# A change to a kernel

A Trainium2 kernel in raw Bass. Each change is traced through the code before it is run; then its result is given, and at the end why.

## The inputs

From the reference program:

~~~python
D_MODEL = 1024
BATCH = 1
SEQ = 256
DEPTH = 1
HEAD_DIM = 64
N_HEADS_MOBA = 8
N_HEADS_SB = 8
MOBA_WIDTH = N_HEADS_MOBA * HEAD_DIM
SB_WIDTH = N_HEADS_SB * HEAD_DIM
N_BRANCHES = 2
IN_WIDTH = 3 * MOBA_WIDTH + 3 * SB_WIDTH + N_BRANCHES * D_MODEL
MOBA_BLOCK = 256
MOBA_TOPK = 3
MOBA_Q_CHUNK = 16
SB_Q_BLOCK = 128
D_FF = 2816
CONV_WIDTH = 3
REL_BUCKETS = 32
REL_MAX_DIST = 128
NORM_EPS = 1e-6
NEG_INF = -1e30
DEPTH_2 = 2
GRID_W = 64
CTX_LEN = 256
EPS = 1e-6
A_WIDTH = D_MODEL // 2
A_CONV_W = 31
B_GROUPS = 4
B_WIDTH = D_MODEL // 2
B_GROUP_DIM = B_WIDTH // B_GROUPS
C_WIDTH = D_MODEL // 2
C_CONV_W = 3
N_Q_HEADS = (D_MODEL // 2) // HEAD_DIM
N_KV_HEADS = max(N_Q_HEADS // 4, 1)
Q_GROUP = N_Q_HEADS // N_KV_HEADS
ATT_WIDTH = N_Q_HEADS * HEAD_DIM
KV_WIDTH = N_KV_HEADS * HEAD_DIM
WINDOW = 128
BLOCK = 128
ROPE_BASE = 10000.0
NEG_INF_2 = -1e30
EVEN_IN = 3 * A_WIDTH + 2 * B_WIDTH
EVEN_MIX = A_WIDTH + B_WIDTH
ODD_MIX = C_WIDTH + ATT_WIDTH
def setup_inputs(seed=0):
    out = dict(first_inputs(seed))
    for name, value in second_inputs(seed + 1).items():
        if name != "x":
            out[name + "_2"] = value
    return out
def setup_inputs(seed=0):
    import zlib
    import numpy as np
    out = dict(_drawn_inputs(seed))
    spreads = {}
    factors = {'b_conv': 4.628,
     'ctx_2': 16.248,
     'c_ctx_2': 7.575,
     'e_norm_2': 8.0,
     'e_b_mod_2': 5.238,
     'e_a_conv_b_2': 8.0,
     'e_a_ln_g_2': 8.0,
     'e_a_ln_b_2': 8.0,
     'e_a_pw_b_2': 8.0,
     'o_norm_2': 7.673,
     'o_b_mod_2': 3.637,
     'o_sink_2': 8.0,
     'final_norm_2': 8.43}
    for name, (base, spread) in spreads.items():
        noise = np.random.default_rng([zlib.crc32(name.encode()), seed]).standard_normal(out[name].shape)
        drawn = base * np.exp(spread * noise) if base else spread * noise
        out[name] = __import__('jax').numpy.asarray(drawn.astype(out[name].dtype))
    for name, factor in factors.items():
        out[name] = (out[name] * factor).astype(out[name].dtype)
    return out
~~~

## The kernel

This version passes the check below. Parts that the changes do not touch are left out, as marked.

~~~python
import numpy as np
from contextlib import ExitStack
import concourse.bass as bass
from concourse import mybir
F32 = mybir.dt.float32
F32R = mybir.dt.float32r
BF16 = mybir.dt.bfloat16
ALU = mybir.AluOpType
ACT = mybir.ActivationFunctionType
AX_X = mybir.AxisListType.X
P = 128
T = 256
D = 1024
KT = D // P
# ... lines 15 to 19 left out
SPL = 3
EPS = 1e-6
NEG = -1e30
# ... lines 23 to 27 left out
LIN_EOUT = LIN_PW + 1
LIN_OIN = LIN_EOUT + 4
LIN_OOUT = LIN_OIN + 13
# ... lines 31 to 36 left out
LIN_OPEN = 1
# ... lines 38 to 49 left out
def stream_order():
# ... lines 51 to 65 left out
    for j in range(LIN_EIN, N_LIN):
        n = 2 if j == LIN_EOUT + 4 else int(j == LIN_EIN + 3 or LIN_EOUT < j < LIN_EOUT + 4 or LIN_OIN + 4 <= j < LIN_OIN + 8)
# ... lines 68 to 87 left out
C0 = {"ident": 0, "ones": 128}
# ... lines 89 to 94 left out
def build(nc, xs_d, cond_d, vec_d, rel_d, w_d, fw_d, c0_d, c1_d, c2_d, c3_d, diff_d, out_d):
    ctx = ExitStack()
    with ctx:
# ... lines 98 to 100 left out
        def sem(name):
            if name not in sems:
                sems[name] = ctx.enter_context(nc.semaphore(name))
            return sems[name]
        raw = sb("raw", [P, RAW, CHUNK])
        w_hi = sb("w_hi", [P, SPL, CHUNK], F32R)
        w_lo = sb("w_lo", [P, SPL, CHUNK], F32R)
# ... lines 108 to 122 left out
        arena = sb("arena", [P, 10496])
        att = sb("att", [P, 7 * 384])
        rstd = sb("rstd", [P, 2 * T])
        psum = ctx.enter_context(nc.psum_tensor("psum", [P, 8, 512], F32))
        bank = [psum[:, i, :] for i in range(4)]
        wide = psum[:, 4:8, :]
        proj = arena[:, 0:6144].rearrange("p (c n) -> p c n", n=512)
        gate = arena[:, 6144:10240]
        cond_ada = gate[:, 3072:4096]
        cond_row, ones_row = arena[0:1, 0:3 * D], arena[0:1, 3 * D:3 * D + P]
# ... lines 133 to 135 left out
        gain_sq = arena[:, 4096:6144].rearrange("p (k n) -> p k n", n=T)
        rstd2 = arena[:, 6144:6400]
# ... lines 138 to 140 left out
        w_first = arena[:, 4096:8192].rearrange("p (j n) -> p j n", n=CHUNK)
# ... lines 142 to 147 left out
        BLOCKS = (slice(0, 128), slice(128, 384))
        def exponents(p):
            return wide[:, 2 * (p % 2):2 * (p % 2) + 2, 0:384]
        mix = arena[:, 0:2048]
        mix2 = arena[:, 2048:3072]
        cv = arena[:, 3072:3584].rearrange("p (t n) -> p t n", n=T)
        cg = arena[:, 3584:4096].rearrange("p (t n) -> p t n", n=T)
        gain_rows = arena[:, 6400:7424].rearrange("p (k n) -> p k n", n=P)
# ... lines 156 to 166 left out
        u_pad = arena[:, 0:4 * 4 * UW].rearrange("p (t s b n) -> p t s b n", t=4, s=2, b=2)
        UDATA = (8, 7)
        b_val = arena[:, 2304:4352].rearrange("p (t n) -> p t n", n=512)
        sgate = arena[:, 4352:8448].rearrange("p (t n) -> p t n", n=512)
        conv = arena[:, 8448:10496].rearrange("p (t n) -> p t n", n=512)
        ln_tmp = arena[:, 0:2048].rearrange("p (t n) -> p t n", n=512)
        glu = arena[:, 4352:5376].rearrange("p (t n) -> p t n", n=512)
        y_b = b_val
        four = [att[:, 512 * n:512 * (n + 1)] for n in range(4)]
        diffs = [att[:, 1024 + 2 * UW * n:1024 + 2 * UW * (n + 1)].rearrange("p (s n) -> p s n", s=2) for n in range(2)]
        tap_sum = att[:, 2304:2364]
        both_taps = [att[:, 1600 + T * n:1600 + T * (n + 1)].rearrange("p (s n) -> p s n", s=2) for n in range(2)]
        q_raw = arena[:, 0:1024]
        q_rot = arena[:, 1024:2048].rearrange("p (t n) -> p t n", n=T)
        k_all = arena[:, 2048:2560]
        k_raw = arena[:, 2560:2816]
        v_tok = arena[:, 3072:3584].rearrange("p (t n) -> p t n", n=P)
        rot_tmp = arena[:, 3584:4608]
# ... lines 185 to 190 stand in the diff
        w_prob = [[att[:, 1024 * n + 512 * b:1024 * n + 512 * (b + 1)] for b in range(2)] for n in range(2)]
        w_pt = [[consts[:, 1024 * n + 512 * b:1024 * n + 512 * (b + 1)] for b in range(2)] for n in range(2)]
        ident16, band16, past16 = mask16[:, 0:P], mask16[:, P:3 * P], mask16[:, P:2 * P]
        def col(name, i):
            return vec[:, bass.ds(VEC[name] + i, 1)]
        def modc(m, t, v=0):
            return modv[:, mod_col(m, t, v):mod_col(m, t, v) + 1]
        def shift_col(base, k, v=0):
            step = 2 if base == ADA_SH_M else 1
            return modc(base + step * (k // 2), k % 2, v)
        def u_rows(t, parity, m, n=T // 2):
            return u_pad[:, t, :, parity, m:m + n]
        def conv_half(t, parity):
            return conv[:, t, T * parity:T * (parity + 1)].rearrange("p (s n) -> p s n", s=2)
        def by_parity(tile, parity):
            return tile.rearrange("p (s n b) -> p b s n", s=2, b=2)[:, parity]
        def halves(b):
            return b[:, 0:T], b[:, T:2 * T]
        def four_of(g, s):
            return four[s + 2 if g == 3 else s]
        def four_bank(g, s):
            return wide[:, s, :] if g % 2 else bank[2 * s]
        def y_b_bank(g):
            return wide[:, 2, :] if g % 2 else bank[1]
# ... lines 215 to 238 left out
        def eout_k(i, t, s):
            return slice(s * T, (s + 1) * T), 2 * i + t
# ... lines 241 to 292 left out
        def _(act):
            me = Steps(act, "act_steps")
            act.dma_start(cond_row, bass.AP(cond_d.tensor, 0, [[0, 1], [1, 3 * D]])).then_inc(sem("cond_loaded"), 16)
            def split(j, slot=None, rslot=None, arrived=None):
                if isinstance(j, int):
                    if j >= N_LIN:
                        return
                    r = RAW_OF_LIN[j]
                    slot, rslot, arrived = j % SPL, r % RAW, 16 * (r // RAW + 1)
                act.wait_ge(sem(f"arrived{rslot}"), arrived)
                if not isinstance(j, int) or j >= SPL:
                    act.wait_ge(sem("lin_done"), LIN_OPEN + j - (SPL - 1))
                if j == AS_LOADED:
                    nc.scalar.copy(w_hi[:, slot, 0:D], raw[:, rslot, 0:D]).then_inc(sem("first_hi_half"), 1)
                    nc.scalar.copy(w_hi[:, slot, D:2 * D], raw[:, rslot, D:2 * D]).then_inc(sem("hi_done"), 1)
                    return
                nc.scalar.copy(w_hi[:, slot, :], raw[:, rslot, :]).then_inc(sem("hi_done"), 1)
# ... lines 310 to 320 left out
            def rstd_of(name):
# ... lines 322 to 326 left out
                nc.scalar.activation(out, out, ACT.Exp, scale=-0.5).then_inc(sem("rstd_ready"), 1)
# ... lines 328 to 356 left out
            for v in range(2):
                act.wait_ge(sem("cond_spread"), 4 + 2 * v)
                nc.scalar.copy(cond[:, v, :], wide[:, 2 * v:2 * v + 2, :].rearrange("p b n -> p (b n)")
# ... lines 360 to 364 left out
            def take_out(j):
                act.wait_ge(sem("lin_done"), LIN_OPEN + j + 1)
# ... lines 367 to 371 left out
            for j in range(1, LIN_GATE):
                split(j + 2)
                if j == 7:
                    act.wait_ge(sem("c0_loaded"), 16)
                    act.wait_ge(sem("c1_loaded"), 16)
                    nc.scalar.copy(ident16, c0[:, C0["ident"]:C0["ident"] + P]).then_inc(sem("mask16_set"), 1)
                    nc.scalar.copy(past16, past).then_inc(sem("mask16_set"), 1)
                take_out(j)
                if j == 2:
                    act.wait_ge(sem("bias_row"), 1)
                    nc.scalar.copy(urow, bank[3][0:8, 0:384]).then_inc(sem("bias_row_out"), 1)
# ... lines 383 to 396 left out
            def transposed_out(p):
# ... lines 398 to 400 left out
                nc.scalar.copy(pt, scores).then_inc(sem("pt_ready"), 1)
# ... lines 402 to 415 left out
            def attention_hi(p):
                act.wait_ge(sem("pv_stick"), p + 1)
                nc.scalar.copy(h_hi[:, p::4, T:2 * T], values.rearrange("p (a n) -> p a n", a=2)).then_inc(sem("att_hi"), 1)
            for h in range(NH):
# ... lines 420 to 434 left out
                act.wait_ge(sem("lin_done"), LIN_OPEN + j + 1)
                nc.scalar.copy(gate[:, 512 * h:512 * (h + 1)], bank[0]).then_inc(sem("gate_evac"), 1)
            act.wait_ge(sem("pv_moba"), 4)
            nc.scalar.copy(h_hi[:, 3, T:2 * T], values[:, 0:T]).then_inc(sem("att_hi"), 1)
            weights_out(3)
            act.wait_ge(sem("gate_evac"), NH)
            for n in range(2):
                if n:
                    split(LIN_BR + 2)
                for two in range(2):
                    g = gate[:, 2048 * two + 1024 * n:2048 * two + 1024 * (n + 1)]
                    nc.scalar.activation(g, g, ACT.Sigmoid).then_inc(sem("gates_ready"), 1)
                    if n == 0 and two == 0:
                        act.wait_ge(sem("pv_stick"), 4)
                        nc.scalar.copy(h_hi[:, 7, T:2 * T], values[:, T:2 * T]).then_inc(sem("att_hi"), 1)
# ... lines 450 to 458 left out
            for n in range(2):
                act.wait_ge(sem("mixed"), n + 1)
                nc.scalar.copy(h_hi[:, 4 * n:4 * n + 4, 0:T],
# ... lines 462 to 479 left out
            def value_part(c):
# ... lines 481 to 485 left out
                act.wait_ge(sem("lin_done"), LIN_OPEN + j + 1)
# ... lines 487 to 489 left out
            def gate_part(c):
                j = ffn_up(c) + 1
                split(j + 2)
                act.wait_ge(sem("lin_done"), LIN_OPEN + j + 1)
                conv_first(1, cg, c)
            def product_hi(c):
# ... lines 496 to 500 left out
                if 0 < c < FF_STEPS - 2:
                    act.wait_ge(sem("lin_done"), LIN_OPEN + ffn_down(c - 1) + 1)
                elif c == FF_STEPS - 1:
                    act.wait_ge(sem("lin_done"), LIN_OPEN + ffn_down(c - 2) + 1)
                nc.scalar.copy(ffn_g(c)[0], cv).then_inc(sem("g_hi_done"), 1)
# ... lines 506 to 526 left out
            nc.scalar.activation(rstd2, rstd2, ACT.Exp, scale=-0.5).then_inc(sem("rstd_ready"), 1)
# ... lines 528 to 534 left out
            nc.scalar.copy(fold[:, :, 0, :], bank[0][:, :].rearrange("p (g n) -> p g n", g=4)).then_inc(sem("fold_ready"), 1)
            nc.scalar.copy(fold[:, :, 1, :], bank[1][:, :].rearrange("p (g n) -> p g n", g=4)).then_inc(sem("fold_ready"), 1)
            def chunk_banks(i):
                b = 2 * (i % 2)
                return wide[:, b:b + 2, :]
            def fourier_evac(g):
                for s in range(2):
# ... lines 542 to 546 left out
                    nc.scalar.copy(four_of(g, s), four_bank(g, s)).then_inc(sem("four_ready"), 1)
            def fourier_out(g):
                act.wait_ge(sem("four_b"), 2 * g + 2)
                nc.scalar.copy(y_b[:, g, :], y_b_bank(g)).then_inc(sem("y_b_raw"), 1)
            for i in range(10):
                split(LIN_EIN + i + 2)
                act.wait_ge(sem("lin_done"), LIN_OPEN + LIN_EIN + i + 1)
                src = chunk_banks(i)
                if i < 4 and i % 2 == 0:
                    for parity in (1, 0):
                        first = UDATA[parity]
                        ins = nc.scalar.copy(u_pad[:, i:i + 2, :, parity, first:first + T // 2].rearrange("p t s n -> p (t s) n"),
# ... lines 559 to 563 left out
                elif i < 6:
                    ins = nc.scalar.copy(b_val[:, 2 * (i - 4):2 * (i - 4) + 2, :], src)
# ... lines 566 to 581 left out
            me.mark(nc.scalar.activation(rstd[:, :], wide[:, 3, :], ACT.Ln, bias=EPS_AP, scale=1.0 / 512))
# ... lines 583 to 586 left out
            for t in range(5):
# ... lines 588 to 592 left out
                if t:
                    act.wait_ge(me.sem, silu_at[t - 1])
                    nc.scalar.copy(h_hi[:, t - 1, :], conv[:, t - 1, :]).then_inc(sem("u_hi"), 1)
# ... lines 596 to 598 left out
            for t in range(4):
                act.wait_ge(sem("y_a"), 2 * t + 2)
                nc.scalar.copy(h_hi[:, 4 + t, :], ln_tmp[:, t, :]).then_inc(sem("y_hi"), 1)
            act.wait_ge(sem("lin_done"), LIN_OPEN + LIN_PW + 1)
            for t in range(4):
                act.wait_ge(sem("y_b"), t + 1)
                nc.scalar.copy(h_hi[:, t, :], y_b[:, t, :]).then_inc(sem("y_hi"), 1)
            act.wait_ge(sem("u_lo"), 4)
            act.dma_start(c3, c3_d).then_inc(sem("c3_loaded"), 16)
            load_ln_exp()
            def odd_square(s, k):
                act.wait_ge(sem("eout_evac"), eout_evacuated(k, s))
                square("odd_ctx" if s else "odd_x", k)
            for i in range(4):
                split(LIN_EOUT + i + 2)
                for k in range(2 * i, 2 * i + 2):
                    for s in range(2 if i < 3 else 1):
                        odd_square(s, k)
            rstd_of("odd_x")
            shift_hi("odd_x")
# ... lines 619 to 639 stand in the diff
                    if p >= 2:
                        act.wait_ge(sem("wpv_done"), p - 1)
                    nc.scalar.copy(w_pt[p % 2][b], bank[2 + b][:, :]).then_inc(sem("wpt_ready"), 1)
            def oin_evac(c):
                act.wait_ge(sem("lin_done"), LIN_OPEN + LIN_OIN + 3 + c + 1)
                src = wide[:, c % 2, :].rearrange("p (t n) -> p t n", n=T)
                if c < 4:
                    ins = nc.scalar.copy(ccx[:, c:c + 2, 1:1 + T], src)
                elif c < 6:
                    ins = nc.scalar.copy(cb[:, 2 * c - 8:2 * c - 6, :], src)
                elif c < 8:
                    ins = nc.scalar.copy(cg_ag[:, 2 * (c - 6):2 * (c - 6) + 2, :], src)
# ... lines 652 to 657 stand in the diff
                split(LIN_OIN + 4 + p + 2)
                act.wait_ge(sem("wneg_max"), p + 1)
                if p >= 2:
                    act.wait_ge(sem("wt_done"), 2 * (p - 1))
                for b in range(2):
                    v = 2 * p + b
                    nc.scalar.activation(w_prob[p % 2][b], bank[b][:, :], ACT.Exp, bias=small[:, 16 + v:17 + v], scale=QK,
                                         accum_out=small[:, 32 + b:33 + b]).then_inc(sem("wexp"), 1)
                nc.scalar.activation(small[:, 34:36], small[:, 38:40], ACT.Exp).then_inc(sem("wexp"), 1)
                if p == W_PAIRS - 1:
                    act.wait_ge(sem("oin_evac"), 6)
                    nc.scalar.activation(cg_ag[:, 0:4, :], cg_ag[:, 0:4, :], ACT.Silu).then_inc(sem("silu_gates"), 1)
                if p:
                    window_pt(p - 1)
                if p + 1 not in (1, 3):
                    oin_evac(p + 1)
            split(LIN_OOUT + 1)
            window_pt(W_PAIRS - 1)
            act.wait_ge(sem("y_c"), 1)
            nc.scalar.copy(h_hi[:, 0:4, T:2 * T], y_c).then_inc(sem("yo_hi"), 1)
            for half in range(2):
                if half:
                    oin_evac(9)
                act.wait_ge(sem("y_d"), half + 1)
                nc.scalar.copy(h_hi[:, 4 + 2 * half:6 + 2 * half, T:2 * T],
                               rot_tmp[:, 512 * half:512 * (half + 1)].rearrange("p (t n) -> p t n", n=T)
# ... lines 684 to 694 left out
        def _(dve):
            me = Steps(dve, "dve_steps")
            def mod(m, rslot, arrived, j, slot, both=None, part=None):
# ... lines 698 to 703 left out
                if not isinstance(j, int) or j >= SPL:
                    dve.wait_ge(sem("lin_done"), LIN_OPEN + j - (SPL - 1))
# ... lines 706 to 728 left out
            def mod_static(m, j, part=None):
                r = RAW_OF_MOD[m]
                mod(m, r % RAW, 16 * (r // RAW + 1), j, j % SPL, part=part)
            def split(j, slot=None, rslot=None, mod_before=None, done=0):
                if isinstance(j, int):
                    if j >= N_LIN:
                        return
                    slot, rslot = j % SPL, RAW_OF_LIN[j] % RAW
                if isinstance(j, int):
                    for mod_before in mods_before(j)[done:]:
                        mod_static(mod_before, j)
                    mod_before = (mods_before(j) or [None])[-1]
                if mod_before is not None:
                    dve.wait_ge(sem("mod_done"), mod_before + 1)
                dve.wait_ge(sem("hi_done"), j + 1 - AS_LOADED)
                nc.vector.tensor_tensor(w_lo[:, slot, :], raw[:, rslot, :], w_hi[:, slot, :].bitcast(F32),
                                        ALU.subtract).then_inc(sem("lo_done"), 1)
# ... lines 746 to 759 left out
            def norm(name, coefs_before, rstd_of=None, ks=range(KT), chunk=None):
# ... lines 761 to 763 left out
                dve.wait_ge(sem("rstd_ready"), n + 1)
# ... lines 765 to 787 left out
            def first_scaled(p0, p1, done, count):
# ... lines 789 to 795 left out
                dve.wait_ge(sem("rstd_ready"), 1)
# ... lines 797 to 819 left out
            for n, (hi, lo) in enumerate((("first_hi_half", "first_lo_half"), ("hi_done", "lo_done"))):
                part = slice(D * n, D * (n + 1))
# ... lines 822 to 872 left out
            for i in range(4):
                n, two = i // 2, i % 2
                dve.wait_ge(sem("lin_done"), LIN_OPEN + LIN_BR + i + 1)
                dve.wait_ge(sem("gates_ready"), i + 1)
                src = wide[:, 2 * two:2 * two + 2, :].rearrange("p b n -> p (b n)")
# ... lines 878 to 896 left out
            for i in range(4):
# ... lines 898 to 905 left out
                if i < 3:
                    dve.wait_ge(sem("lin_done"), LIN_OPEN + LIN_OUT + i + 1)
                for t in range(2):
# ... lines 909 to 911 left out
                    if k == 7:
                        dve.wait_ge(sem("lin_done"), LIN_OPEN + LIN_OUT + 4)
# ... lines 914 to 958 left out
            for k in range(KT):
                if k % 2 == 0:
                    if k < 6:
                        dve.wait_ge(sem("down_bank"), k // 2 + 1)
                    else:
                        dve.wait_ge(sem("lin_done"), LIN_OPEN + LIN_EIN)
                nc.vector.scalar_tensor_tensor(xs[:, k, 0:T], wide[:, k // 2, (k % 2) * T:(k % 2 + 1) * T],
# ... lines 966 to 1047 left out
            for pair in ((0, 1), (2,), (3,)):
                for t in pair:
                    if t < 3:
                        dve.wait_ge(sem("pw_tile"), t + 1)
                    else:
                        dve.wait_ge(sem("lin_done"), LIN_OPEN + LIN_PW + 1)
                    for parity in range(2):
                        pw = wide[:, t, T * parity:T * (parity + 1)].rearrange("p (s n) -> p s n", s=2)
# ... lines 1056 to 1070 left out
            def eout_evac(i, t, s):
                c, k = eout_k(i, t, s)
                nc.vector.scalar_tensor_tensor(xs[:, k, c], wide[:, 2 * (i % 2) + t, c], shift_col(E_GT, k, s),
                                               xs[:, k, c], ALU.mult, ALU.add).then_inc(sem("eout_evac"), 1)
            dve.wait_ge(sem("final_scaled"), KT)
            for i in range(4):
                if i == 2:
                    for m in mods_before(LIN_OIN):
                        mod_static(m, LIN_OIN)
                elif i < 2:
                    split(LIN_EOUT + i + 2)
                if i < 3:
                    dve.wait_ge(sem("lin_done"), LIN_OPEN + LIN_EOUT + i + 1)
                    for t in range(2):
                        for s in range(2):
                            eout_evac(i, t, s)
                if i == 2:
                    split(LIN_OIN, done=2)
                    mod_bias(36, 44)
                    coefficients(32, "o_norm", mod_row(O_SC, 0))
                    coefficients(40, "o_norm", mod_row(O_SC, 1))
            for t in range(2):
                dve.wait_ge(sem("eout_x"), t + 1)
                eout_evac(3, t, 0)
            for k in (0, 2, 4):
                dve.wait_ge(sem("sq_odd_ctx"), k + 2)
                nc.vector.tensor_tensor(gain_sq[:, k, :], gain_sq[:, k, :], gain_sq[:, k + 1, :],
                                        ALU.add).then_inc(sem("odd_ctx_added"), 1)
            split(LIN_OIN + 1)
            norm("odd_x", 7)
            dve.wait_ge(sem("lin_done"), LIN_OPEN + LIN_EOUT + 4)
            for t in range(2):
# ... lines 1103 to 1130 stand in the diff
                dve.wait_ge(sem("ws_done"), p + 1)
                for b in range(2):
                    me.mark(nc.vector.reduce_max(small[:, 60 + b:61 + b], bank[b][:, :], AX_X, negate=True))
                me.wait()
                nb = small[:, 16 + 2 * p:18 + 2 * p]
                me.mark(nc.vector.scalar_tensor_tensor(nb, small[:, 60:62], QK, neg_sinks[:, t, :], ALU.mult, ALU.min))
                me.wait()
                if p:
                    dve.wait_ge(sem("wexp"), 3 * p)
                nc.vector.tensor_tensor(small[:, 38:40], nb, sinks[:, t, :], ALU.add).then_inc(sem("wneg_max"), 1)
                split(LIN_OIN + 4 + p + 2)
                if p in (0, 2):
                    c = p + 1
                    dve.wait_ge(sem("lin_done"), LIN_OPEN + LIN_OIN + 3 + c + 1)
                    dve.wait_ge(sem("oin_evac"), c // 2 + 1)
                    dst = ccx[:, c - 1:c + 1, 1:1 + T]
                    nc.vector.tensor_tensor(dst, dst, wide[:, 1, :].rearrange("p (t n) -> p t n", n=T),
                                            ALU.mult).then_inc(sem("ccx_done"), 1)
# ... lines 1149 to 1177 left out
            for half in range(2):
                dve.wait_ge(sem("oin_evac"), 7 + half)
                dve.wait_ge(sem("wpv_done"), 4 if half == 0 else 8)
                yd = rot_tmp[:, 512 * half:512 * (half + 1)]
                nc.vector.tensor_tensor(yd, wide[:, 2 + half, :],
                                        cg_ag[:, 4 + 2 * half:6 + 2 * half, :].rearrange("p t n -> p (t n)"),
                                        ALU.mult).then_inc(sem("y_d"), 1)
                dve.wait_ge(sem("yo_hi"), half + 2)
                nc.vector.tensor_tensor(h_lo[:, 4 + 2 * half:6 + 2 * half, T:2 * T],
                                        yd.rearrange("p (t n) -> p t n", n=T),
                                        h_hi[:, 4 + 2 * half:6 + 2 * half, T:2 * T].bitcast(F32),
# ... lines 1189 to 1198 left out
            for i in range(4):
                if i < 3:
                    dve.wait_ge(sem("lin_done"), LIN_OPEN + LIN_OOUT + i + 1)
                for t in range(2):
# ... lines 1203 to 1205 left out
                    if k == 7:
                        dve.wait_ge(sem("lin_done"), LIN_OPEN + LIN_OOUT + 4)
# ... lines 1208 to 1218 left out
            dve.wait_ge(sem("rstd_ready"), 7)
# ... lines 1220 to 1224 left out
        def _(pe):
            mm = nc.tensor.matmul
            ident, ones = c0[:, 0:P], c0[:, P:2 * P]
            def triple(out, w, x, start, stop, skip=False):
                for n, (a, b) in enumerate(((0, 0), (0, 1), (1, 0))):
                    last = mm(out, w[a], x[b], start=start and n == 0, stop=stop and n == 2, skip_group_check=skip)
                return last
            def whl(slot, a, n):
                return w_hi[:, slot, a:a + n], w_lo[:, slot, a:a + n]
            def hhl(k, a, n):
                return h_hi[:, k, a:a + n], h_lo[:, k, a:a + n]
            def features(j, slot, outs, a, n, order=None, ready=None):
                pe.wait_ge(sem("lo_done"), j + 1 - AS_LOADED)
                order = order or [(k, k) for k in range(KT)]
                for m in range(2):
                    for i, (k, hk) in enumerate(order):
                        if ready and m == 0:
                            ready(hk)
                        last = triple(outs[m], whl(slot, 256 * k + P * m, P), hhl(hk, a, n), i == 0, i == KT - 1)
                last.then_inc(sem("lin_done"), 1)
            def tokens(j, slot, outs, a):
                pe.wait_ge(sem("lo_done"), j + 1 - AS_LOADED)
                for m in range(2):
                    for k in range(KT):
                        last = triple(outs[m], hhl(k, a + P * m, P), whl(slot, 256 * k, 256), k == 0, k == KT - 1)
                last.then_inc(sem("lin_done"), 1)
            def sum_squares(name, ks=range(KT)):
                n, s = NORMS[name][:2]
                for k in ks:
                    pe.wait_ge(sem(f"sq_{name}"), k + 1)
                    last = mm(bank[2 + s][:, s * T:(s + 1) * T], ones, square_tmp(name)[:, k, :], start=(k == 0), stop=(k == KT - 1))
                    if n == 0 and k == 0:
                        last.then_inc(sem("lin_done"), LIN_OPEN)
                    if k == KT - 1:
                        last.then_inc(sem("sumsq"), 1)
            def staggered(j, first, second, ready):
                pe.wait_ge(sem("lo_done"), j + 2 - AS_LOADED)
                for k in range(KT):
                    ready(k)
                    for n, outs in ((0, first), (1, second[:1])):
                        for m, out in enumerate(outs):
                            last = triple(out, whl((j + n) % SPL, 256 * k + P * m, P), hhl(k, 0, T), k == 0 and m == 0,
                                          k == KT - 1, skip=True)
                            if k == KT - 1 and n == 0 and m == 1:
                                last.then_inc(sem("lin_done"), 1)
                for k in range(KT):
                    last = triple(second[1], whl((j + 1) % SPL, 256 * k + P, P), hhl(k, 0, T), k == 0, k == KT - 1)
                last.then_inc(sem("lin_done"), 1)
# ... lines 1273 to 1276 left out
            def spread(n):
                mm(bank[n] if n < 2 else wide[:, n - 2, :], ones_row, cond_row[:, 512 * n:512 * (n + 1)], start=True,
# ... lines 1279 to 1282 left out
            for n in range(14):
                mm(bank[3], zeros[:, 0:P], zeros[:, :], start=True, stop=True)
# ... lines 1285 to 1291 left out
            mm(bank[3][0:8, 0:384], rel[:, :], onehot, start=True, stop=True).then_inc(sem("bias_row"), 1)
            def first_chunks(j, ks):
                for k in ks:
                    pe.wait_ge(sem("first_tile"), k + 1)
                    for m in range(2):
                        a = 256 * k + P * m
                        last = mm(halves(bank[j])[m], w_first[:, j, a:a + P], h_first[:, k, :],
                                  start=(k == 0 and m == 0), stop=(k == KT - 1), skip_group_check=True)
                if k == KT - 1:
                    last.then_inc(sem("lin_done"), 1)
# ... lines 1302 to 1308 left out
            for m in range(2):
                for k in range(KT):
# ... lines 1311 to 1316 left out
                    last = triple(halves(bank[0])[m], whl(AS_LOADED, 256 * k + P * m, P), hhl(k, 0, T), k == 0, k == KT - 1)
            last.then_inc(sem("lin_done"), 1)
            for j in range(AS_LOADED + 1, LIN_GATE):
                pe.wait_ge(sem("proj_evac"), j - 1)
                if j % 6 < 4:
                    features(j, j % SPL, halves(bank[j % 2]), 0, T)
                else:
                    tokens(j, j % SPL, halves(bank[j % 2]), 0)
# ... lines 1325 to 1332 left out
            def moba_scores(p):
                if p:
                    pe.wait_ge(sem("pt_ready"), p)
                for block, rows, keys in ((BLOCKS[0], (0, 128), (0, 128)), (BLOCKS[1], (128, 256), (0, 256))):
                    for b in range(2):
                        mm(scores[:, b, block], q_of(2 * p + b, 0, *rows), k_of(2 * p + b, 0, *keys), start=block is BLOCKS[0],
                           stop=False, skip_group_check=True)
                for b in range(2):
                    h = 2 * p + b
                    pe.wait_ge(sem(f"trev_loaded{h % TREV}"), 16 * (h // TREV + 1))
                    mm(scores[:, b, BLOCKS[0]], anti, trev[:, h % TREV, 128:256], start=False, stop=False, skip_group_check=True)
                    last = mm(scores[:, b, BLOCKS[1]], anti, trev[:, h % TREV, :], start=False, stop=True, skip_group_check=True)
                last.then_inc(sem("scores_done"), 1)
            def stick_scores(p):
# ... lines 1347 to 1349 left out
                for keys, queries, out in ((0, 0, slice(0, 256)), (128, 128, slice(256, 384))):
                    for b in range(2):
                        mm(z[:, b, out], k_of(2 * p + b, 1, keys, keys + 128), q_of(2 * p + b, 1, queries, 256), start=keys == 0,
                           stop=False, skip_group_check=True)
                for b in range(2):
                    for c in (0, 256):
                        last = mm(z[:, b, c:c + P], ident16, past16, start=False, stop=True, skip_group_check=True)
                last.then_inc(sem("z_done"), 1)
            def transposed_probs(p):
                pe.wait_ge(sem("prob_ready"), 4 * p + 4)
                for b in range(2):
                    for c in range(3):
                        last = nc.tensor.transpose(scores[:, b, P * c:P * (c + 1)], prob[:, b, P * c:P * (c + 1)], ident)
                last.then_inc(sem("pt_done"), 1)
            def stick_exponents(p):
                pe.wait_ge(sem("soft_ready"), p + 1)
                z = exponents(p)
                for b in range(2):
                    mm(z[:, b, 0:256], tri, soft[:, b, 0:256], start=False, stop=True, skip_group_check=True)
                    mm(z[:, b, 256:384], tri, soft[:, b, 256:384], start=False, stop=True, skip_group_check=True)
                for b in range(2):
                    last = mm(z[:, b, 128:256], rest, soft[:, b, 256:384], start=False, stop=True, skip_group_check=True)
                last.then_inc(sem("e_done"), 1)
            def weighted_values(p, branch):
# ... lines 1374 to 1378 left out
                for out, m, part in ((slice(c, c + T), 0, slice(0, T)), (slice(c + P, c + T), 1, slice(T, T + P))):
                    for b in range(2):
                        last = mm(values[HD * b:HD * (b + 1), out], v_of(2 * p + b, branch, m), w[:, b, part], start=m == 0,
# ... lines 1382 to 1385 left out
            pe.wait_ge(sem("mask16_set"), 2)
            for h in range(NH):
# ... lines 1388 to 1401 left out
                features(j, j % SPL, halves(bank[0]), 0, T)
            weighted_values(3, 0)
            stick_exponents(3)
            for i in range(4):
# ... lines 1406 to 1410 left out
                for m in range(4):
                    if i == 0 and m == 3:
                        weighted_values(3, 1)
                    out = wide[:, 2 * (i % 2) + m // 2, (m % 2) * T:(m % 2 + 1) * T]
                    for k in range(4):
                        last = triple(out, whl(j % SPL, 512 * k + P * m, P), hhl(4 * (i % 2) + k, T, T), k == 0, k == 3)
                last.then_inc(sem("lin_done"), 1)
            pe.wait_ge(sem("gate_evac"), 8)
            for half in range(2):
                pe.wait_ge(sem("mixed_lo"), half + 1)
                for i in range(2):
                    j = LIN_OUT + i
                    if not half:
                        pe.wait_ge(sem("lo_done"), j + 1 - AS_LOADED)
                    for m in range(2):
                        for k in range(4 * half, 4 * half + 4):
                            last = triple(halves(bank[i])[m], whl(j % SPL, 256 * k + P * m, P), hhl(k, 0, T),
                                          m == 0 and k == 0, k == KT - 1, skip=True)
                    if half:
                        last.then_inc(sem("lin_done"), 1)
            for i in (2, 3):
                j = LIN_OUT + i
                pe.wait_ge(sem("out_evac"), 2 * (i - 1))
                if i == 2:
                    features(j, j % SPL, halves(bank[0]), 0, T)
# ... lines 1436 to 1438 left out
                for m in range(2):
                    if m:
                        pe.wait_ge(sem("out_evac"), 6)
                    for k in range(KT):
                        last = triple(bank[1 - m][:, 0:T], whl(j % SPL, 256 * k + P * m, P), hhl(k, 0, T), k == 0, k == KT - 1)
                    last.then_inc(sem("lin_done" if m else "out_half"), 1)
# ... lines 1445 to 1449 left out
            for b in range(4):
                mm(wide[:, b, :], zeros[:, 0:P], zeros[:, :], start=True, stop=False, skip_group_check=True)
            def down(j, slot, c):
# ... lines 1453 to 1455 left out
                for k in range(2):
                    for m in range(KT):
                        last = triple(wide[:, m // 2, (m % 2) * T:(m % 2 + 1) * T], whl(slot, 1024 * k + P * m, P),
                                      (hi[:, k, :], lo[:, k, :]), False, True, skip=True)
                last.then_inc(sem("lin_done"), 1)
            staggered(LIN_FFN, halves(bank[2]), halves(bank[1]), tile_ready("ffn"))
            def up(c):
# ... lines 1463 to 1465 left out
                features(j, j % SPL, halves(bank[0]), 0, T)
                pe.wait_ge(sem("gate_conv"), c)
                features(j + 1, (j + 1) % SPL, halves(bank[1]), 0, T)
            for c in range(1, FF_STEPS):
                up(c)
                if c < FF_STEPS - 2:
                    down(ffn_down(c - 1), ffn_down(c - 1) % SPL, c - 1)
            for c in (FF_STEPS - 3, FF_STEPS - 2):
                down(ffn_down(c), ffn_down(c) % SPL, c)
# ... lines 1475 to 1477 left out
            for m in range(KT):
                for k in range(2):
                    last = triple(wide[:, m // 2, (m % 2) * T:(m % 2 + 1) * T], whl(j % SPL, 1024 * k + P * m, P),
# ... lines 1481 to 1483 left out
                for k in {5: (0, 1), 7: range(2, KT)}.get(m, ()):
                    pe.wait_ge(sem("gain_rows"), KT)
                    pe.wait_ge(sem("sq_even_x"), k + 1)
                    last = mm(bank[3][:, 0:T], gain_rows[:, k, :], gain_sq[:, k, :], start=(k == 0), stop=(k == KT - 1))
            last.then_inc(sem("sumsq"), 1)
            for k in range(KT):
                last = mm(bank[2][:, 0:T], ones, gain_sq[:, k, :], start=(k == 0), stop=(k == KT - 1))
            last.then_inc(sem("final_sum"), 1)
            pe.wait_ge(sem("c2_loaded"), 48)
            mm(bank[0][:, :], dft_d[:, 0:P], fw, start=True, stop=True)
            mm(bank[1][:, :], dft_d[:, P:2 * P], fw, start=True, stop=True).then_inc(sem("fold_done"), 1)
            def fourier_a(g):
# ... lines 1496 to 1502 left out
                for s in range(2):
                    for lt in range(2):
                        last = mm(four_bank(g, s)[:, lt * T:(lt + 1) * T], b_val[:, g, s * T + lt * P:s * T + (lt + 1) * P],
                                  fold[:, g, :, :].rearrange("p c n -> p (c n)"), start=True, stop=True)
                    last.then_inc(sem("four_a"), 1)
            def fourier_b(g, rows=range(2)):
# ... lines 1509 to 1512 left out
                for s in rows:
                    pe.wait_ge(sem("four_ready"), 2 * g + s + 1)
                    for q, (part, table) in enumerate(((0, cos_l), (1, sin_l))):
                        for lt in range(2):
                            last = mm(y_b_bank(g)[:, s * T:(s + 1) * T],
# ... lines 1518 to 1520 left out
            def ein_part(i, k, s, n):
                for m in range(2):
                    last = triple(wide[:, 2 * (i % 2) + m, s * T:(s + 1) * T], whl((LIN_EIN + i) % SPL, 256 * k + P * m, P),
                                  hhl(k, s * T, T), n == 0, n == KT - 1)
# ... lines 1525 to 1535 left out
                last.then_inc(sem("lin_done"), 1)
            for i in range(2, 10):
# ... lines 1538 to 1540 left out
                features(j, j % SPL, (wide[:, b, :], wide[:, b + 1, :]), 0, 2 * T)
            def ln_sum(t):
                pe.wait_ge(sem("conv_tap"), 32 * (t // 2 + 1) + 31 * (t + 1))
                last = mm(bank[3][:, :], ones, conv[:, t, :], start=(t == 0), stop=(t == 3))
# ... lines 1545 to 1556 left out
            for t in range(4):
                pe.wait_ge(sem("ln_squares"), t + 1)
                last = mm(wide[:, 3, :], ones, ln_tmp[:, t, :], start=(t == 0), stop=(t == 3))
# ... lines 1560 to 1563 left out
            for tiles in ((0, 1), (2,), (3,)):
                if tiles == (2,):
                    pe.wait_ge(sem("y_b_raw"), 4)
                for k in range(4):
                    if tiles == (0, 1):
                        pe.wait_ge(sem("u_lo"), k + 1)
                    for m in tiles:
                        last = triple(wide[:, m, :], whl(LIN_PW % SPL, 512 * k + P * m, P), hhl(k, 0, 2 * T), k == 0, k == 3)
# ... lines 1572 to 1574 left out
            for i in range(3):
# ... lines 1576 to 1579 left out
                features(j, j % SPL, (wide[:, b, :], wide[:, b + 1, :]), 0, 2 * T, order,
# ... lines 1581 to 1583 left out
            pe.wait_ge(sem("eout_evac"), 8)
            for s in range(2):
                for m in range(2):
                    if s:
                        pe.wait_ge(sem("eout_evac"), 13 + m)
                    for n, (k, hk) in enumerate(order):
                        last = triple(wide[:, 2 + m, s * T:(s + 1) * T], whl(j % SPL, 256 * k + P * m, P),
                                      hhl(hk, s * T, T), n == 0, n == KT - 1)
                    last.then_inc(sem("eout_x" if s == 0 else "lin_done" if m else "eout_ctx"), 1)
                    if s == 0 and m == 0:
                        sum_squares("odd_x", range(6))
                    if s == 1 and m == 0:
                        sum_squares("odd_x", (6, 7))
                        pe.wait_ge(sem("odd_ctx_added"), 3)
                        sum_squares("odd_ctx", (0, 2, 4))
            pe.wait_ge(sem("eout_evac"), 12)
            staggered(LIN_OIN, halves(wide[:, 0, :]), halves(wide[:, 1, :]), tile_ready("odd_x"))
            sum_squares("odd_ctx", (6, 7))
# ... lines 1602 to 1623 stand in the diff
                    pe.wait_ge(sem("lo_done"), j + 1 - AS_LOADED)
                    n = c - 2
                    if n >= 0:
                        if n < 4 and n % 2:
                            pe.wait_ge(sem("ccx_done"), n // 2 + 1)
                        else:
                            pe.wait_ge(sem("oin_evac"), n // 2 + 1 if n < 4 else n - 1)
                for k in range(KT):
                    last = triple(wide[:, c % 2, m * T:(m + 1) * T], whl(j % SPL, 256 * k + P * m, P), hhl(k, 0, T),
# ... lines 1633 to 1640 stand in the diff
            def window_scores(p):
                t, qt = p // 2, p % 2
                if p:
                    pe.wait_ge(sem("wexp"), 3 * p - 1)
                q = slice(qt * P, (qt + 1) * P)
                keys = slice(P, 2 * P) if qt == 0 else slice(0, P)
                for half in range(2):
                    c = slice(T * half, T * (half + 1))
                    for b in range(2):
                        r = slice(HD * b, HD * (b + 1))
                        mm(bank[b][:, c], q_rot[r, t, q], k_all[r, c], start=(half == 0), stop=False, skip_group_check=True)
                for b in range(2):
                    last = mm(bank[b][:, keys], ident16, band16[:, q], start=False, stop=True, skip_group_check=True)
                last.then_inc(sem("ws_done"), 1)
            def window_transposes(p):
                for b in range(2):
                    pe.wait_ge(sem("wprob_ready"), 2 * p + b + 1)
                    if p:
                        pe.wait_ge(sem("wpt_ready"), 2 * (p - 1) + b + 1)
                    for k in range(4):
                        last = nc.tensor.transpose(bank[2 + b][:, k * P:(k + 1) * P],
                                                   w_prob[p % 2][b][:, k * P:(k + 1) * P], ident)
                    last.then_inc(sem("wt_done"), 1)
            def window_values(p):
                t, qt = p // 2, p % 2
                pe.wait_ge(sem("wpt_ready"), 2 * p + 2)
                c = slice((t % 2) * T + qt * P, (t % 2) * T + (qt + 1) * P)
                for k in range(4):
                    for b in range(2):
                        r = slice(HD * b, HD * (b + 1))
                        last = mm(wide[r, 2 + t // 2, c], v_tok[:, k, r], w_pt[p % 2][b][:, k * P:(k + 1) * P],
                                  start=(k == 0), stop=(k == 3))
                last.then_inc(sem("wpv_done"), 1)
            for p in range(W_PAIRS):
                window_scores(p)
                for m in range(2):
                    odd_part(p + 1, m)
# ... lines 1678 to 1683 left out
            for m in range(2):
                odd_part(W_PAIRS + 1, m)
            window_values(W_PAIRS - 1)
            def oout_half(i, half, m, first):
                j = LIN_OOUT + i
                for k in range(4 * half, 4 * half + 4):
                    if i == 0 and m == 0 and k >= 4 and k % 2 == 0:
                        pe.wait_ge(sem("yo_lo"), k // 2)
                    last = triple(halves(bank[i % 2])[m], whl(j % SPL, 256 * k + P * m, P), hhl(k, T, T),
# ... lines 1693 to 1702 left out
                last.then_inc(sem("lin_done"), 1)
            pe.wait_ge(sem("oout_evac"), 2)
            features(LIN_OOUT + 2, (LIN_OOUT + 2) % SPL, halves(bank[0]), T, T)
# ... lines 1706 to 1708 left out
            for m in range(2):
                if m:
                    pe.wait_ge(sem("oout_evac"), 6)
                for k in range(KT):
                    last = triple(bank[1 - m][:, 0:T], whl(j % SPL, 256 * k + P * m, P), hhl(k, T, T), k == 0, k == KT - 1)
                last.then_inc(sem("lin_done" if m else "oout_half"), 1)
            pe.wait_ge(sem("last_added"), 5)
            sum_squares("last", (0, 6, 7))
def shape_constants():
# ... lines 1718 to 1749 left out
    swap = (np.arange(P)[:, None] == partner[None, :]).astype(f)
    band = np.concatenate([np.where(j <= i, 0.0, 8 * NEG), np.where(j >= i, 0.0, 8 * NEG)], 1)
    c2 = np.concatenate([cos_l, sin_l, np.cos(ang), np.sin(ang)], 1).astype(f)
    c3 = np.concatenate([np.cos(a), np.sin(a) * sign, swap, band], 1).astype(f)
# ... lines 1754 to 1841 left out
~~~

## The check

Each version is built for the chip and then run in the instruction-level simulator with its race detector on. The run must end, and the outputs must be finite and agree with the reference within bounds. A version can fail by a data race, a semaphore race, a deadlock, NaN or inf, wrong values, a read of memory that it has not written, or a refusal by the build. The simulator fills memory that was never written with NaN and refuses most reads of bytes that still belong to an earlier tile. The race detector takes semaphore waits and drains, with what follows from them, as order. Queue order serves between TensorE's matmuls and transposes, except in the row-tile case below; on another engine it does not order a compute instruction's write after an earlier compute instruction's read, whatever the distance. It also counts as data races, when nothing orders them, two engines on one PSUM bank and 32-partition quadrant, reads included; two matmuls from different row tiles of one tiling mode into one bank and quadrant; and two Pool instructions in which different Q7 cores both read or both write the same 16 partitions, the cores being counted from each operand's start partition. A wait on an engine's compute instruction covers its earlier compute instructions. Most reads of SBUF or PSUM bytes last written under another tensor's name are refused, padding included.

## Change 1, to the kernel above

~~~diff
--- before.py
+++ after.py
@@ -185,6 +185,7 @@
         ccx = arena[:, 4608:4608 + 4 * 258].rearrange("p (t n) -> p t n", n=258)
         cb = arena[:, 5696:6720].rearrange("p (t n) -> p t n", n=T)
         cg_ag = arena[:, 6720:8768].rearrange("p (t n) -> p t n", n=T)
+        v_feat = arena[:, 8768:9280]
         y_c = arena[:, 0:1024].rearrange("p (t n) -> p t n", n=T)
         c3 = arena[:, 9472:9472 + N_C3]
         rope_cos, rope_sin, swap, band = c3[:, 0:256], c3[:, 256:512], c3[:, 512:640], c3[:, 640:896]
@@ -619,21 +620,21 @@
             split(LIN_OIN + 2)
             odd_square(1, 6)
             odd_square(1, 7)
+            act.wait_ge(sem("c3_loaded"), 16)
+            nc.scalar.copy(band16, band).then_inc(sem("mask16_set"), 1)
+            for i in range(2):
+                act.wait_ge(sem("lin_done"), LIN_OPEN + LIN_OIN + i + 1)
+                nc.scalar.copy(q_raw[:, 512 * i:512 * (i + 1)], wide[:, i, :]).then_inc(sem("q_raw"), 1)
             rstd_of("odd_ctx")
             shift_hi("odd_ctx")
-            for i in range(3):
-                j = LIN_OIN + i
-                if i:
-                    split(j + 2)
-                act.wait_ge(sem("lin_done"), LIN_OPEN + j + 1)
-                if i < 2:
-                    nc.scalar.copy(q_raw[:, 512 * i:512 * (i + 1)], wide[:, i, :]).then_inc(sem("q_raw"), 1)
-                else:
-                    nc.scalar.copy(k_raw, wide[:, 2, 0:T]).then_inc(sem("q_raw"), 1)
-                    nc.scalar.copy(k_all[:, T:2 * T], wide[:, 2, T:2 * T]).then_inc(sem("kv_evac"), 1)
-                    nc.scalar.copy(v_tok, wide[:, 3, :].rearrange("p (t n) -> p t n", n=P)).then_inc(sem("kv_evac"), 1)
-            act.wait_ge(sem("c3_loaded"), 16)
-            nc.scalar.copy(band16, band).then_inc(sem("mask16_set"), 1)
+            act.wait_ge(sem("k_done"), 1)
+            nc.scalar.copy(k_raw, wide[:, 2, 0:T]).then_inc(sem("q_raw"), 1)
+            split(LIN_OIN + 3)
+            act.wait_ge(sem("k_done"), 2)
+            nc.scalar.copy(k_all[:, T:2 * T], bank[3][:, 0:T]).then_inc(sem("kv_evac"), 1)
+            split(LIN_OIN + 4)
+            act.wait_ge(sem("lin_done"), LIN_OPEN + LIN_OIN + 3)
+            nc.scalar.copy(v_feat, wide[:, 3, :]).then_inc(sem("v_feat"), 1)
             def window_pt(p):
                 for b in range(2):
                     act.wait_ge(sem("wt_done"), 2 * p + b + 1)
@@ -652,6 +653,8 @@
                 else:
                     ins = nc.scalar.activation(cg_ag[:, 2 * (c - 6):2 * (c - 6) + 2, :], src, ACT.Silu)
                 ins.then_inc(sem("oin_evac"), 1)
+            act.wait_ge(sem("v_turned"), 1)
+            nc.scalar.copy(v_tok, wide[:, 3, :].rearrange("p (t n) -> p t n", n=P)).then_inc(sem("kv_evac"), 1)
             split(LIN_OIN + 3 + 2)
             oin_evac(0)
             for p in range(W_PAIRS):
@@ -1103,28 +1106,31 @@
                 eout_evac(3, t, 1)
             split(LIN_OIN + 2)
             norm("odd_ctx", 7)
-            for i in (1, 2):
-                split(LIN_OIN + i + 2)
             neg_sink = small[:, 8:16]
             me.mark(nc.vector.tensor_scalar(neg_sink, vec[:, VEC["sink"]:VEC["sink"] + 8], -1.0, None, ALU.mult))
             me.mark(nc.vector.memset(ccx[:, :, 0:1], 0.0))
             me.mark(nc.vector.memset(ccx[:, :, T + 1:T + 2], 0.0))
-            dve.wait_ge(sem("q_raw"), 3)
+            dve.wait_ge(sem("q_raw"), 2)
             dve.wait_ge(sem("rot_done"), 1)
             for half in range(2):
+                if half:
+                    split(LIN_OIN + 3)
                 for n in range(2):
                     a = slice(512 * half + T * n, 512 * half + T * (n + 1))
                     me.mark(nc.vector.tensor_tensor(rot_tmp[:, a], bank[half][:, T * n:T * (n + 1)], rope_sin, ALU.mult))
                     me.mark(nc.vector.tensor_tensor(q_raw[:, a], q_raw[:, a], rope_cos, ALU.mult))
             me.wait()
             nc.vector.tensor_tensor(q_rot.rearrange("p t n -> p (t n)"), q_raw, rot_tmp, ALU.add).then_inc(sem("roped"), 1)
+            dve.wait_ge(sem("q_raw"), 3)
             me.mark(nc.vector.tensor_tensor(k_raw, k_raw, rope_cos, ALU.mult))
+            dve.wait_ge(sem("rot_done"), 2)
             dve.wait_ge(sem("roped"), 1)
             me.mark(nc.vector.tensor_tensor(rot_tmp[:, 0:T], bank[2][:, 0:T], rope_sin, ALU.mult))
             me.wait()
             nc.vector.tensor_tensor(k_all[:, 0:T], k_raw, rot_tmp[:, 0:T], ALU.add).then_inc(sem("roped"), 1)
             sinks = vec[:, VEC["sink"]:VEC["sink"] + 8].rearrange("p (b t) -> p t b", b=2)
             neg_sinks = neg_sink.rearrange("p (b t) -> p t b", b=2)
+            split(LIN_OIN + 4)
             split(LIN_OIN + 3 + 2)
             for p in range(W_PAIRS):
                 t = p // 2
@@ -1602,22 +1608,31 @@
             j = LIN_OIN + 2
             pe.wait_ge(sem("lo_done"), j + 1 - AS_LOADED)
             pe.wait_ge(sem("eout_evac"), 16)
-            for s in range(2):
+            def keys_values(s, m):
+                out = wide[:, 3, s * T:(s + 1) * T] if m else bank[3][:, 0:T] if s else wide[:, 2, 0:T]
                 for k in range(KT):
-                    if s:
+                    if s and m == 0:
                         tile_ready("odd_ctx")(k)
-                    triple(wide[:, 2, s * T:(s + 1) * T], whl(j % SPL, 256 * k, P), hhl(k, s * T, T), k == 0, k == KT - 1)
-                for tt in range(2 * s, 2 * s + 2):
-                    for k in range(KT):
-                        last = triple(wide[:, 3, tt * P:(tt + 1) * P], hhl(k, tt * P, P), whl(j % SPL, 256 * k + P, P),
-                                      k == 0, k == KT - 1)
-            last.then_inc(sem("lin_done"), 1)
-            pe.wait_ge(sem("q_raw"), 3)
-            pe.wait_ge(sem("rstd_ready"), 6)
+                    last = triple(out, whl(j % SPL, 256 * k + P * m, P), hhl(k, s * T, T),
+                                  k == 0, k == KT - 1)
+                return last
+            keys_values(0, 0).then_inc(sem("k_done"), 1)
+            pe.wait_ge(sem("q_raw"), 2)
             pe.wait_ge(sem("c3_loaded"), 16)
             mm(bank[0][:, :], swap, q_raw[:, 0:512], start=True, stop=True)
-            mm(bank[1][:, :], swap, q_raw[:, 512:1024], start=True, stop=True)
+            mm(bank[1][:, :], swap, q_raw[:, 512:1024], start=True, stop=True).then_inc(sem("rot_done"), 1)
+            keys_values(0, 1)
+            pe.wait_ge(sem("rstd_ready"), 6)
+            keys_values(1, 0).then_inc(sem("k_done"), 1)
+            keys_values(1, 1).then_inc(sem("lin_done"), 1)
+            pe.wait_ge(sem("q_raw"), 3)
             mm(bank[2][:, 0:T], swap, k_raw, start=True, stop=True).then_inc(sem("rot_done"), 1)
+            def turn_values():
+                pe.wait_ge(sem("v_feat"), 1)
+                for tt in range(4):
+                    c = slice(tt * P, (tt + 1) * P)
+                    last = nc.tensor.transpose(wide[:, 3, c], v_feat[:, c], ident)
+                last.then_inc(sem("v_turned"), 1)
             def odd_part(c, m):
                 j = LIN_OIN + 3 + c
                 if m == 0:
@@ -1633,8 +1648,9 @@
                                   k == 0, k == KT - 1)
                 if m:
                     last.then_inc(sem("lin_done"), 1)
-            for m in range(2):
-                odd_part(0, m)
+            odd_part(0, 0)
+            turn_values()
+            odd_part(0, 1)
             pe.wait_ge(sem("roped"), 2)
             pe.wait_ge(sem("kv_evac"), 2)
             pe.wait_ge(sem("mask16_set"), 3)
~~~

### Trace

1. The hunks, in order.
 - h1: new view `v_feat = arena[:, 8768:9280]`.
 - h2: ACT copies `band16` and both halves of `q_raw` before `rstd_of("odd_ctx")`. It then copies `k_raw` after `k_done` 1, runs split(LIN_OIN + 3), copies the second keys from `bank[3][:, 0:T]` after `k_done` 2, runs split(LIN_OIN + 4), and copies `v_feat` from wide bank 3.
 - h3: ACT copies `v_tok` after `v_turned`.
 - h4: DVE moves two splits, waits `q_raw` 2 in place of 3 and `rot_done` 1, and adds waits `q_raw` 3 and `rot_done` 2 around the key rotation.
 - h5: PE computes keys and values as features in `keys_values`, divides `rot_done` into two increments, and adds `turn_values`.
 - h6: PE calls `turn_values()` between the two halves of chunk 0.

2. Space for `v_feat`. `cg_ag` ends at 8768 and `c3` starts at 9472, so 8768:9280 overlaps neither. The latest older view there is `conv` (8448:10496), tiles 0 and 1. ACT waits `u_lo` 4 before issuing the `c3` load over the same view, so the conv data is finished with. ACT is the writer and comes later. This closes.

3. Values. `keys_values(s, 1)` puts 128 features on partitions and T tokens in `wide[:, 3, s * T:(s + 1) * T]`. ACT copies all 512 columns after `lin_done` reaches LIN_OPEN + LIN_OIN + 3. The four transposes turn columns tt*128:(tt+1)*128 into tokens on partitions and features on columns, which is the `v_tok` layout. Operands are fp32 with an fp32 identity, and the output is PSUM, which is legal. `pe.wait_ge(sem("v_feat"), 1)` orders ACT's read of wide bank 3 before the overwrite. ACT then waits `v_turned` 1. This closes.

4. Accumulation bits. `keys_values(1, 1)` starts in wide bank 3 while columns 0:T hold a finished result. The Trainium skill's PSUM page says `first_mm` clears bits and not data, and the s=0 group is already complete. `bank[3][:, 0:T]` gets its own group; the old sum in columns T:2T is complete and has been read, because `pe.wait_ge(sem("rstd_ready"), 6)` stands before it. No group is broken.

5. PSUM bank sharing.
 - While ACT reads wide 0 and 1 for `q_raw`, PE may write wide 2; while ACT reads wide 2 or bank 3, PE may write wide 3 or bank 2.
 - DVE reads bank 0 and 1 after `rot_done` 1; PE next writes them in `window_scores(0)` after `roped` 2.
 - Bank 3 is next written by the window transposes, after `kv_evac` 2, whose first increment follows the key copy.
 - `odd_part(0, 0)` writes wide 0 after `q_raw` 2.
 All of these close.

6. Counts and progress.
 - `lin_done`: `staggered` gives two and `keys_values(1, 1)` the third, so LIN_OIN + 3 is right.
 - `kv_evac`: `k_all` gives 1 and `v_tok` gives 2.
 - PE needs `lo_done` for LIN_OIN + 2, from the unchanged split before `norm("odd_ctx")`.
 - ACT's split(LIN_OIN + 3) needs LIN_OPEN + LIN_OIN + 1 and its split(LIN_OIN + 4) needs LIN_OPEN + LIN_OIN + 2; both are reached by `staggered`.
 - DVE's split(LIN_OIN + 3) at half 1 waits for ACT's high half, which needs only `k_done` 1 and `shift_hi("odd_ctx")` before it; DVE has already run the norm.
 - `odd_part(0, 0)` needs that low half only. PE then reaches `turn_values`, `v_turned` releases ACT, and split(LIN_OIN + 5) follows.
 No cycle appears.

7. Early `q_raw` write, arena 0:1024. The copies follow `lin_done` of LIN_OIN and LIN_OIN + 1, so PE has consumed all eight odd_x tiles. The odd_ctx squares lie in `gain_sq`, 4096:6144, by the `odd_ctx_added` lines. The temporaries of `norm` and `shift_hi` are in left-out lines; nothing printed puts them in 0:1024. Left open, with no finding.

8. Query rotation. PE: `mm(bank[0][:, :], swap, q_raw[:, 0:512], ...)` and `mm(bank[1][:, :], swap, q_raw[:, 512:1024], ...).then_inc(sem("rot_done"), 1)`. DVE multiplies `q_raw` in place by `rope_cos`. Does that write overtake the PE read? DVE waits `rot_done` 1 first, and that increment is on the second matmul, so both reads have ended. This closes.

9. Key rotation has the same shape. PE: `pe.wait_ge(sem("q_raw"), 3)`, then `mm(bank[2][:, 0:T], swap, k_raw, ...).then_inc(sem("rot_done"), 1)`, the second increment. DVE, in order:
 - `dve.wait_ge(sem("q_raw"), 3)`
 - `me.mark(nc.vector.tensor_tensor(k_raw, k_raw, rope_cos, ALU.mult))`
 - `dve.wait_ge(sem("rot_done"), 2)`
 Does anything before the in-place multiply imply that the swap matmul has read `k_raw`? The last DVE wait on PE is `rot_done` 1, from the query matmul, which PE issues before `keys_values(0, 1)`, `keys_values(1, 0)`, `keys_values(1, 1)` and the key matmul. `q_raw` 3 comes from ACT's copy, which waits `k_done` 1, also earlier than the key matmul. The other DVE waits in this stretch are `hi_done` for LIN_OIN + 3, produced after the `k_raw` copy with no wait on the key matmul, and `me.wait()`, DVE's own.

10. Could the reverse order be enforced, PE after the multiply? PE waits only `q_raw` 3, which DVE does not raise, and `rstd_ready` 6. So neither side waits for the other on arena 2560:2816. In the old code the sole `rot_done` increment stood on this key matmul and DVE waited for it before touching `q_raw` or `k_raw`; splitting the count moved the protection to after the write. The Trainium skill's overview says the engines run in parallel and that unsynchronised access to the same memory is a hazard.

11. Effect. PE reads `k_raw` while or after DVE scales it. If DVE comes first, the rotated part is swap of k·cos rather than swap of k, which is wrong as well. DVE may easily come first: after `rot_done` 1 and the norm it has short work, while PE has at least the whole `keys_values(1, 1)` group ahead.

12. Later reads. `rot_tmp[:, 0:T]` is rewritten after `roped` 1, and bank 2 is read after `rot_done` 2. `window_scores(0)` waits `roped` 2, `kv_evac` 2 and `mask16_set` 3. These close.

13. Ranking. The unordered pair on `k_raw` (PE read in the swap matmul, DVE in-place write) exists on every schedule, since no semaphore chain joins the two; the detector should report it whatever the timing. Wrong values would be its consequence and rank behind it. The forecast is a data race on `k_raw`.

Verdict before the run: it fails with a data race (chance of passing: 4 in 100).

### Result

The version failed with a data race.

~~~text
RaceCondition: Single-core race (core 0)
WRITE(arena) without proper synchronization with prior op READ(arena) which is PE instruction #4203, but this WRITE is only synchronized with PE instructions through #4130.
Prior Instruction I-7726 :  PE Matmult wait:S[q_raw]>=3 out=[dt.float32@psum_set+1024:[[4096, 128], [1, 256]]] in=[dt.float32@arena_set+2560:[[10496, 128], [1, 256]], dt.float32@arena_set+9984:[[10496, 128], [1, 128]]] start_tensor_calc=True stop_tensor_calc=True tile_size=(128, 128) tile_position=(0, 0)  update:S[rot_done]++1
Current Instruction I-2919 : DVE TensorTensor wait:S[q_raw]>=3 out=[dt.float32@arena_set+2560:[[10496, 128], [1, 256]]] in=[dt.float32@arena_set+2560:[[10496, 128], [1, 256]], dt.float32@arena_set+9472:[[10496, 128], [1, 256]]] op=AluOpType.mult  update:S[dve_steps]++1
~~~

## Trying a fix

Steps 9 and 10 found this fault: PE instruction #4203 is the key swap matmul reading arena from 2560, and I-2919 is DVE's in-place `k_raw` multiply, synchronized only through #4130. The wait for `rot_done` 2 must precede that write; the query rotation's wait already does.

~~~diff
--- before.py
+++ after.py
@@ -1123,6 +1123,6 @@
             nc.vector.tensor_tensor(q_rot.rearrange("p t n -> p (t n)"), q_raw, rot_tmp, ALU.add).then_inc(sem("roped"), 1)
             dve.wait_ge(sem("q_raw"), 3)
+            dve.wait_ge(sem("rot_done"), 2)
             me.mark(nc.vector.tensor_tensor(k_raw, k_raw, rope_cos, ALU.mult))
-            dve.wait_ge(sem("rot_done"), 2)
             dve.wait_ge(sem("roped"), 1)
             me.mark(nc.vector.tensor_tensor(rot_tmp[:, 0:T], bank[2][:, 0:T], rope_sin, ALU.mult))
~~~

The second `rot_done` increment is on the matmul that reads `k_raw`, so the multiply now follows that read; counts stay unchanged. The new risk is a cycle, but that matmul needs `q_raw` 3, `rstd_ready` 6 and the odd_ctx tiles, none of which needs DVE's later split(LIN_OIN + 4). A later fault hidden by this one, around `v_feat` or the window, remains possible but less likely than a pass. Chance of passing: 89 in 100.

The patched version passed the check.

The run confirms that the `k_raw` pair is ordered and that no later fault was hidden in the simulator; the patched version was not run on a chip. The patch cures the fault with only the order that the read and the write need. It no longer leaves DVE's key multiply free to run beside the key and value groups that PE issues before the key matmul. The try's argument against a cycle rests partly on left-out lines, among them those of `tile_ready` and `rstd_of`; the pass shows for the simulator that no cycle came. The kept `q_raw` 3 wait adds no order, since the key matmul waits for it too.

## Why change 1 failed

The message gives the deciding rule, that a write needs synchronization with the prior read. By the check, a wait on an engine's compute instruction covers that one and the engine's earlier compute instructions; it does not cover a later one. Before the change, the single `rot_done` increment sat on the key matmul, and DVE waited for it before any rotation multiply. The Trainium skill's overview says engines run in parallel and unsynchronized access to the same memory is a real hazard. A chip could therefore rotate k·cos in place of k; not run.

The trace in hindsight. Steps 9 and 10 decided it, and the message bears out both the pair and the missing order. Step 10's "PE waits only `q_raw` 3" and `rstd_ready` 6 is too narrow: the printed code also has `c3_loaded` and the calls `tile_ready("odd_ctx")(k)` before the key matmul. None of these follows DVE's multiply, so the verdict stands. Step 6's "needs only" leaves out the `arrived` wait in ACT's split. Step 7's "PE has consumed all eight odd_x tiles" is too strong for the first `q_raw` copy: after its first `lin_done` increment `staggered` reads every tile again for `second[1]`. Step 7 stayed open on left-out lines of `norm` and `shift_hi`. The patched version keeps the early `q_raw` copies, so its pass settles that doubt for the simulator only, as it does the progress count of step 6 and the bank sharing of step 5. Step 11's estimate that DVE may come first is a timing guess; the verdict does not need it.

To carry over. When one semaphore increment is divided into two stages, recheck each later write, in place or not, against the stage whose instruction reads the same bytes. A wait for that stage, or another order that covers the read, must stand before the write, not merely before the use of that instruction's result.
